# A change to a kernel

A Trainium2 kernel in raw Bass. Each change is traced through the code before it is run; then its result is given, and at the end why.

## The inputs

From the reference program:

~~~python
D_MODEL = 1024
BATCH = 1
SEQ = 256
DEPTH = 2
N_HEADS_MLA = 8
MLA_QK_NOPE = 64
MLA_QK_ROPE = 32
MLA_V = 64
MLA_Q_RANK = 768
MLA_KV_RANK = 256
MLA_QK = MLA_QK_NOPE + MLA_QK_ROPE
N_HEADS_SB = 8
SB_HEAD = 64
N_HEADS_MOBA = 8
MOBA_HEAD = 64
MOBA_BLOCK = 256
MOBA_TOPK = 3
MOBA_Q_CHUNK = 32
Q_BLOCK = 128
ROPE_THETA = 500000.0
PARTIAL_ROPE_DIM = MOBA_HEAD // 4
D_FF = 4 * D_MODEL
N_BRANCH = 3
EPS = 1e-6
NEG_INF = -1e30
W_MLA = N_HEADS_MLA * MLA_V
W_SB = N_HEADS_SB * SB_HEAD
W_MOBA = N_HEADS_MOBA * MOBA_HEAD
IN_SPLITS = (MLA_Q_RANK, MLA_KV_RANK, MLA_QK_ROPE, 3 * W_SB, 3 * W_MOBA, N_BRANCH * D_MODEL)
D_IN = sum(IN_SPLITS)
SPLIT_POINTS = [int(v) for v in np.cumsum(IN_SPLITS)[:-1]]
N_A_LAYERS = DEPTH // 2
N_B_LAYERS = DEPTH - N_A_LAYERS
N_DENSE = (DEPTH + 1) // 2
N_MOE = DEPTH // 2
ROPE_THETA_2 = 10000.0
LN_EPS = 1e-5
DN_ALPHA = (2.0 * DEPTH) ** 0.25
DN_BETA = (8.0 * DEPTH) ** -0.25
RET_HEADS = 4
RET_DK = D_MODEL // RET_HEADS
NSA_HEADS = 16
def setup_inputs(seed=0):
    out = dict(first_inputs(seed))
    for name, value in second_inputs(seed + 1).items():
        if name != "x":
            out[name + "_2"] = value
    return out
def setup_inputs(seed=0):
    import zlib
    import numpy as np
    out = dict(_drawn_inputs(seed))
    spreads = {}
    factors = {'norm1_g': 3.93,
     'q_norm_g': 8.0,
     'kv_norm_g': 8.0,
     'ret_gn_g_2': 17.796,
     'cmp_k_pe_2': 8.0,
     'cmp_k_w1_2': 2.858,
     'cmp_v_pe_2': 3.748}
    for name, (base, spread) in spreads.items():
        noise = np.random.default_rng([zlib.crc32(name.encode()), seed]).standard_normal(out[name].shape)
        drawn = base * np.exp(spread * noise) if base else spread * noise
        out[name] = __import__('jax').numpy.asarray(drawn.astype(out[name].dtype))
    for name, factor in factors.items():
        out[name] = (out[name] * factor).astype(out[name].dtype)
    return out
~~~

## The kernel

This version passes the check below. Parts that the changes do not touch are left out, as marked.

~~~python
from contextlib import ExitStack
import numpy as np
import concourse.bass as bass
from concourse import mybir
F32 = mybir.dt.float32
F32R = mybir.dt.float32r
BF16 = mybir.dt.bfloat16
I32 = mybir.dt.int32
ALU = mybir.AluOpType
ACT = mybir.ActivationFunctionType
AX = mybir.AxisListType.X
P = 128
S = 256
NT = S // P
# ... lines 15 to 19 left out
UROWS = 2
UCOLS = 512
USIZE = UROWS * UCOLS
KB = D // P
HD = 64
NH = 8
# ... lines 26 to 36 left out
NSA_H, NSA_G = 16, 4
CMP_LEN, CMP_STRIDE, N_CMP, CMP_HID = 32, 16, 15, 256
# ... lines 39 to 47 left out
    chunks, after, own = [(0, "b", i * 512, i * 512) for i in range(4)], [-2] * FIRST_MODS, [True] * FIRST_MODS
# ... lines 49 to 61 left out
MOD_CHUNKS, MOD_AFTER, MOD_OWN = modulation_schedule()
RAW_MODS = [m for m, own in enumerate(MOD_OWN) if not own]
# ... lines 64 to 70 stand in the diff
def mods_after(unit):
    return [m for m, after in enumerate(MOD_AFTER) if after == unit]
# ... lines 73 to 79 stand in the diff
                ("minus_from", P), ("minus", P), ("earlier", P), ("causal", 2 * P), ("iota", P),
                ("cmp_mask", 2 * N_CMP), ("cmp_valid", 2 * N_CMP), ("ret_cos", 2 * P), ("ret_sin", 2 * P),
# ... lines 82 to 86 left out
NCONST = _n
NFIRST = CONST_AT["minus_from"][0]
def shape_constants():
# ... lines 90 to 114 left out
    const = np.concatenate([np.asarray(parts[n], f) for n, _ in CONST_WIDTHS], axis=1)
# ... lines 116 to 123 left out
    def at(self, name, more=0):
        v = self.n.get(name, 0) + more
        for reg, stride in self.loops:
            if stride.get(name):
                v = reg * stride[name] + v
        return v
    def add(self, name, k=1):
        self.n[name] = self.n.get(name, 0) + k
# ... lines 132 to 153 left out
        unit = self.n["unit"] - 1
# ... lines 155 to 169 left out
    before, loops = dict(c.n), c.loops
# ... lines 171 to 183 left out
def program(nc, a, consts, decays, out):
    ctx = ExitStack()
    with ctx:
        def sb(name, shape, dt=F32):
            return ctx.enter_context(nc.sbuf_tensor(name, shape, dt))
        def sem(name):
            return ctx.enter_context(nc.semaphore(name))
# ... lines 191 to 193 left out
        const = sb("const", [P, NCONST])
# ... lines 195 to 201 left out
        mod_a = sb("mod_a", [P, 3 * D])
# ... lines 203 to 205 left out
        att = sb("att", [P, 6144])
# ... lines 207 to 216 left out
        ps = ctx.enter_context(nc.psum_tensor("ps", [P, 8, 512], F32))
        with ExitStack() as attentions:
            proj = attentions.enter_context(nc.sbuf_tensor("proj", [P, NT, 2560], F32))
            qT = attentions.enter_context(nc.sbuf_tensor("qT", [P, NH, S], F32))
            kT = attentions.enter_context(nc.sbuf_tensor("kT", [P, NH, S], F32))
# ... lines 222 to 230 left out
        def k_(name):
            return const[:, CONST_AT[name][0]:CONST_AT[name][1]]
# ... lines 233 to 244 left out
        job_ready = sem("job_ready")
        job_act = sem("job_act")
        job_dve = sem("job_dve")
        src_ready = sem("src_ready")
        vec_ready = sem("vec_ready")
        act_ready = sem("act_ready")
# ... lines 251 to 283 left out
        gates = mod_b[:, 0:2 * D].rearrange("p (t n) -> p t n", t=NT)
# ... lines 285 to 306 left out
        CW = NSA_G * N_CMP
# ... lines 308 to 311 left out
        cmp_hid = [att[0:CW, at:at + CMP_HID] for at in (2048, 0)]
        cmp_hidT = att[:, 2304:2304 + 2 * CW].rearrange("p (b n) -> p b n", b=2)
        cmp_hid_heads = att[:, 2560:2560 + 2 * NSA_H * N_CMP].rearrange("p (b n) -> p b n", b=2)
        cmp_w2 = mod_a[:, 0:256].rearrange("p (w b n) -> p w b n", w=2, b=2)
# ... lines 316 to 326 stand in the diff
        own_p = [att[:, i * 1024:(i + 1) * 1024] for i in range(2)]
        own_pT = [att[:, 3072 + i * 1024:3072 + (i + 1) * 1024] for i in range(2)]
# ... lines 329 to 344 left out
        def pe_program(pe, c):
            def clear(e):
                e.wait_ge(t_lo, c.at("t", 2))
                e.wait_ge(job_act, c.at("job_a", 1))
                e.wait_ge(job_dve, c.at("job_d", 1))
# ... lines 350 to 355 left out
            def unit(e, lhs, tiles, k0, banks, width, first, last, blocks=UROWS, at=0):
# ... lines 357 to 365 left out
                for t in range(tiles):
                    for j in range(blocks):
                        w = slice(j * USIZE // blocks, j * USIZE // blocks + width)
                        mm = e.matmul(ps[0:lhs[2], banks[t], at:at + width], lhs[0][:, k0 + j, t * P:t * P + lhs[2]],
                                      wlo[:, slot, w], start=False, stop=last and j == blocks - 1)
                mm.then_inc(unit_used, 1)
# ... lines 372 to 374 left out
            def half_unit(e, lhs, t, ahead, k0, bank, width, first, last, blocks=UROWS, at=0):
# ... lines 376 to 383 left out
                for j in range(blocks):
                    w = slice(j * USIZE // blocks, j * USIZE // blocks + width)
                    mm = e.matmul(ps[:, bank, at:at + width], lhs[0][:, k0 + j, t * P:(t + 1) * P], wlo[:, slot, w],
                                  start=False, stop=last and j == blocks - 1)
                return mm
            def by_tile(e, lhs, group, between={}, tell=False):
                for t in range(NT):
                    for i, (k0, banks, width, first, last, blocks, at) in enumerate(group):
                        for piece in between.get((t, i), ()):
                            piece(e)
                        mm = half_unit(e, lhs, t, i if t == 0 else 0, k0, banks[t], width, first, last, blocks, at)
# ... lines 395 to 558 left out
            def stick_sums(g):
                def piece(e):
                    source(e)
                    for b in range(2):
                        mm = e.matmul(ps[:, 4 + b, :], k_("minus_from"), stick_keep[g][:, b * 512:(b + 1) * 512],
                                      start=True, stop=g == 0)
                        if g:
                            at = (4 * b + 2 * g - 2) * P
                            past = stick_keep[0][:, at:at + 2 * P].rearrange("p (h k) -> p h k", h=2)
                            mm = e.matmul(ps[:, 4 + b, :].rearrange("p (h k) -> p h k", h=2)[:, :, P:S], k_("minus"), past,
                                          start=False, stop=True)
                    mm.then_inc(score_ready, 1)
                return piece
            def stick_outputs(v):
                def piece(e):
                    c.add("prob")
                    e.wait_ge(prob_ready, c.at("prob"))
                    for h in range(NH):
# ... lines 577 to 582 left out
                        mm = e.matmul(ps[:, 5, w], stick_p[0][:, at0:at0 + P], v(1, h), start=False, stop=True)
                    mm.then_inc(pv_ready, 1)
                return piece
            def own_scores(e, i):
# ... lines 587 to 595 left out
                for j in range(n):
                    place_ = j % 2 * per + j // 2
                    head = s * NH + h0 + bank_order(n)[place_]
                    rows_ = slice(head % 2 * HD, head % 2 * HD + HD)
                    at = place_ % per * P * (t + 1)
                    mm = e.matmul(ps[:, bank + j % 2, at:at + P * (t + 1)], qT[rows_, head // 2, t * P:(t + 1) * P],
                                  kT[rows_, kind * NSA_G + head // 4, 0:P * (t + 1)], start=False, stop=j >= n - 2)
                mm.then_inc(score_ready, 1)
# ... lines 604 to 612 left out
            def own_outputs(e, i):
                s, kind, t, h0, n = NSA_GROUPS[i]
                e.wait_ge(job_act, c.at("job_a", -1 if i < NSA_STEPS - 1 else 1))
                e.wait_ge(job_dve, c.at("job_d", -1 if i < NSA_STEPS - 1 else 1))
# ... lines 617 to 619 left out
                for place_, h in enumerate(bank_order(n)):
                    head = s * NH + h0 + h
                    at = (3 + 2 * kind) * 256 + head // 4 * HD
                    for b in range(t + 1):
                        w = slice((place_ * (t + 1) + b) * P, (place_ * (t + 1) + b + 1) * P)
                        mm = e.matmul(ps[:, 4 + t, (h0 + h) * HD:(h0 + h + 1) * HD], own_pT[i % 2][:, w],
                                      proj[:, b, at:at + HD], start=b == 0, stop=b == t)
                if h0 + n == NH:
# ... lines 628 to 638 stand in the diff
                for s in range(2):
                    def fill(e, bank):
# ... lines 641 to 650 left out
            def own_key_turns(kind):
                def piece(e):
                    source(e)
                    for g in range(0, NSA_G, 2):
                        def fill(e, bank):
                            for j in range(2):
                                for t in range(NT):
                                    at = (g + j) * P
                                    tr = e.transpose(ps[:, bank, (j * NT + t) * P:(j * NT + t + 1) * P],
                                                     key_twice[kind][:, t, at:at + P], ident)
                            return tr
                        side_job(e, fill)
                return piece
            def own_query_turns(first):
                def piece(e):
                    source(e)
                    for pair in range(first, first + 4, 2):
                        def fill(e, bank):
                            for j in range(2):
                                for t in range(NT):
                                    at = 1536 + (pair + j) * P
                                    tr = e.transpose(ps[:, bank, (j * NT + t) * P:(j * NT + t + 1) * P],
                                                     proj[:, t, at:at + P], ident)
                            return tr
# ... lines 675 to 695 stand in the diff
                    for i in range(2):
                        unit(e, lhs, tiles, 4 * i, (0, 1), wide, i == 0, i == 1, 4, part * wide)
# ... lines 698 to 711 left out
            def turn_hidden(e, kind):
                e.wait_ge(evac_dve, c.at("chunk", 2))
                if kind is RELU2:
                    e.wait_ge(job_dve, c.at("job_d", 1))
# ... lines 716 to 737 left out
            def mlp(e, src, lhs, hid, width, kind):
                wide, _, pair, tiles = kind
# ... lines 740 to 766 left out
                def at(w, *pieces):
                    c.weave.setdefault(base + SIDE + w, []).extend(pieces)
# ... lines 769 to 859 left out
            def retention(e):
                X, Y = (xh, xl, P), (yh, yl, P)
                values = c.n.get("unit", 0) + 16
                gated, projected = values + 16, values + 32
                def at(i, *pieces):
                    c.weave.setdefault(i, []).extend(pieces)
# ... lines 866 to 932 left out
            def sparse_attention(e):
                base, X = c.n.get("unit", 0), (xh, xl, P)
                def src(t, b):
                    return x[:, t, b * P:(b + 1) * P]
                def at(i, *pieces):
                    c.weave.setdefault(base + i, []).extend(pieces)
# ... lines 939 to 955 left out
                def hidden_turns(e):
# ... lines 957 to 964 left out
                def cmp_heads(e):
                    def keys(e, bank):
                        for b in range(2):
                            mm = e.matmul(ps[:, bank, 0:CW], cmp_w2_twice[:, b * P:(b + 1) * P], cmp_hidT[:, b, :],
                                          start=b == 0, stop=b == 1)
                        return mm
                    def values(e, bank):
                        for s in range(2):
                            for b in range(2):
                                mm = e.matmul(ps[0:CH, bank, s * HD:(s + 1) * HD], cmp_hid_heads[:, b, s * CH:(s + 1) * CH],
                                              cmp_w2[:, 1, b, :], start=b == 0, stop=b == 1)
                        return mm
                    e.wait_ge(job_act, c.at("job_a", 1))
                    e.wait_ge(job_dve, c.at("job_d", 1))
                    job(e, keys)
                    job(e, values)
                at(5, block_turns(1))
                at(6, block_turns(0))
                at(12, source)
# ... lines 984 to 991 stand in the diff
                        w = int(name == "v")
                        if name == "v" and i == 0:
                            source(e)
                        unit(e, (flat_h[w], flat_l[w], CW), 1, i * UROWS, (4 + w,), CMP_HID, i == 0, i == 7)
                        continue
                    if i == 0:
# ... lines 998 to 1005 stand in the diff
                turn(e, lambda t, b: work[:, t, b * P:(b + 1) * P], KB)
# ... lines 1007 to 1009 left out
            def experts(e):
# ... lines 1011 to 1020 left out
                def fill(e, bank):
                    n = 0
                    for b in range(KB):
                        for part, r in ((xh, router_h), (xh, router_l), (xl, router_h)):
                            mm = e.matmul(ps[0:N_EXP, bank, 0:S], r[:, b, :], part[:, b, :],
# ... lines 1026 to 1046 left out
                def gather(b):
                    def columns(half, part):
                        def fill(e, bank):
                            for j in range(4):
                                k = half * 4 + j
                                for t in range(NT):
                                    mm = e.matmul(ps[:, bank, j * P:(j + 1) * P], part[:, t, k * P:(k + 1) * P],
# ... lines 1054 to 1056 left out
                    def rows(t):
                        return lambda e: job(e, lambda e, bank: e.transpose(ps[:, bank, 0:P],
                                                                            onehot[b][:, t, :].bitcast(F32), ident))
# ... lines 1060 to 1145 left out
        def act_program(act, c):
            def split(e, ahead):
                slot, _ = c.slot(ahead)
                at, turn_ = c.raw_slot(ahead)
                src, ready = raw[:, at, :], raw_ready[at]
                if c.expert_slot(ahead):
                    at, turn_ = c.expert_slot(ahead)
                    src, ready = expert_raw[at], expert_ready[at]
                e.wait_ge(ready, turn_ * 16 + 16)
                e.wait_ge(unit_used, c.at("unit", ahead + 1))
                e.activation(whi[:, slot, :], src, ACT.Copy).then_inc(split_hi, 1)
# ... lines 1157 to 1208 left out
            def jobs(e, copies):
                for copy in copies:
                    side = c.parity("job")
                    c.add("job")
                    if side == 0:
                        e.wait_ge(job_ready, c.at("job"))
                        copy(e, 6).then_inc(job_act, 1)
            def plain(dst, src):
                return lambda e, bank: e.activation(dst, src(bank), ACT.Copy)
            def vec(e):
                c.add("vec")
                e.wait_ge(vec_ready, c.at("vec"))
# ... lines 1221 to 1267 left out
            def layer_norm_roots(e, units):
                pass_units(e, 1)
                ready_root(e)
                for t in range(NT):
                    vec(e)
                    e.activation(st[:, 8 + t:9 + t], st[:, t:t + 1], ACT.Sqrt).then_inc(act_ready, 1)
# ... lines 1274 to 1296 left out
            def stick_soft(g):
                def piece(e):
                    soft = stick_p[g]
                    c.add("score")
                    e.wait_ge(score_ready, c.at("score"))
                    e.activation(soft, scores_at, ACT.Abs)
                    e.drain().then_inc(act_ready, 1)
                    e.activation(soft, soft, ACT.Exp, scale=-1.0)
                    e.drain()
                    e.activation(soft, soft, ACT.Ln, bias=1.0).then_inc(act_ready, 1)
                return piece
            def stick_exponential(g):
                def piece(e):
                    c.add("score")
                    vec(e)
                    e.activation(stick_p[g], stick_lb, ACT.Exp).then_inc(prob_ready, 1)
                return piece
            def scaled_copies(dst, scale):
                def copy(h):
                    return lambda e, bank: e.activation(dst[:, h:h + 2, :], ps[:, bank, :].rearrange("p (h s) -> p h s", h=2),
# ... lines 1317 to 1327 stand in the diff
                    vec(e)
                    sc = ps[:, 2 * (i % 2):2 * (i % 2) + 2, :].rearrange("p b n -> p (b n)")
                    for place_, h in enumerate(bank_order(n)):
                        span = slice(place_ * w, (place_ + 1) * w)
                        ex = e.activation(own_p[i % 2][:, span], sc[:, span], ACT.Exp, scale=0.125,
                                          bias=nmax[:, at + place_:at + place_ + 1], accum_out=rsum[:, at + h:at + h + 1])
                    ex.then_inc(own_prob, 1)
# ... lines 1335 to 1346 stand in the diff
                e.wait_ge(unit_used, c.at("unit", RING))
                for t in range(tiles):
# ... lines 1349 to 1358 left out
            def mlp(e, hi, width, kind, end):
                steps, pair = width // kind[0], kind[2]
# ... lines 1361 to 1375 left out
            def layer(e, l):
                base = c.n.get("unit", 0)
                def at(w, *pieces):
                    c.weave.setdefault(base + SIDE + w, []).extend(pieces)
                def lat_squares(first, width, at_):
                    def piece(e):
# ... lines 1382 to 1389 left out
                        if at_:
                            r.then_inc(act_ready, 1)
# ... lines 1392 to 1394 left out
                def keys(t):
                    def piece(e):
# ... lines 1397 to 1401 left out
                        e.activation(dst, src, ACT.Copy).then_inc(key_ready, 1)
# ... lines 1403 to 1456 left out
            def retention(e):
                values = c.n.get("unit", 0) + 16
                gated, projected = values + 16, values + 32
                def at(i, *pieces):
                    c.weave.setdefault(i, []).extend(pieces)
# ... lines 1462 to 1486 left out
            def sparse_attention(e):
                base = c.n.get("unit", 0)
                def at(i, *pieces):
                    c.weave.setdefault(base + i, []).extend(pieces)
                def twice_values(e):
                    e.drain()
                    e.wait_ge(evac_dve, c.at("chunk", 2))
                    for t in range(NT):
                        src = proj[:, t, 256:512].rearrange("p (g r d) -> p g r d", g=NSA_G, r=1)
                        e.activation(work[:, t, 512:1024].rearrange("p (g r d) -> p g r d", g=NSA_G, r=2),
                                     src.broadcast_to([P, NSA_G, 2, HD]), ACT.Copy).then_inc(key_ready, 1)
                def rounded(w):
                    def piece(e):
                        vec(e)
                        e.activation(flat_h[w], flat[w], ACT.Copy).then_inc(act_ready, 1)
                    return piece
                def gelu(w):
                    def piece(e):
                        e.wait_ge(unit_used, c.at("unit", RING - 1))
                        e.activation(cmp_hid[w], ps[0:CW, 4 + w, 0:CMP_HID], ACT.Gelu_apprx_tanh).then_inc(hid_ready, 1)
                    return piece
                def heads(n):
                    return lambda e: jobs(e, own_head_turns(plain)[n:n + 2])
# ... lines 1510 to 1512 left out
                def router_rounded(e):
                    e.wait_ge(extra_small, 80)
                    e.activation(router_h, router, ACT.Copy).then_inc(act_ready, 1)
                at(4, twice_values)
                at(6, lambda e: jobs(e, [shift_copy(1, 0), None]))
                at(7, lambda e: jobs(e, [shift_copy(0, 0), None]))
                at(8, rounded(1))
                at(9, rounded(0))
                at(18, heads(4))
# ... lines 1522 to 1533 stand in the diff
                    at_, through = NSA_COLUMNS[name], c.at("unit", RING)
                    def evacuate(e, side=side, at_=at_, through=through):
                        e.wait_ge(unit_used, through)
                        read = sigmoids if at_ is None else copy_to(proj[:, 0, at_:at_ + 512])
# ... lines 1538 to 1545 left out
            def shift_copy(w, g):
                def copy(e, bank):
                    src = ps[:, bank, :].rearrange("p (g s) -> p g s", g=2)
                    e.activation(kv_shift[w][0:HD, g:g + 2, :], src[0:HD], ACT.Copy)
                    return e.activation(kv_shift[w][HD:P, g:g + 2, 0:S - 1], src[HD:P, :, 1:S], ACT.Copy)
                return copy
            def experts(e):
                turn_second(e)
                e.activation(xth, x[:, :, :], ACT.Copy).then_inc(act_ready, 1)
# ... lines 1555 to 1558 left out
                e.activation(rt[:, 0:16], rt[:, 0:16], ACT.Exp).then_inc(act_ready, 1)
# ... lines 1560 to 1562 left out
                def output(e):
                    e.wait_ge(unit_used, c.at("unit", RING))
                    for n in range(2):
                        e.activation(eh[:, n * 512:(n + 1) * 512], ps[:, 2 + n, :], ACT.Copy).then_inc(out_hi, 1)
# ... lines 1567 to 1591 left out
            act.activation(c_col[:, :], st[:, 16:24], ACT.Silu).then_inc(act_ready, 1)
            vec(act)
            act.activation(st[:, 32:128], st[:, 32:128], ACT.Sin).then_inc(act_ready, 1)
# ... lines 1595 to 1598 left out
            act.activation(st[:, 8:10], st[:, 0:2], ACT.Sqrt, bias=k_("eps"), scale=1.0 / D).then_inc(act_ready, 1)
# ... lines 1600 to 1625 left out
        def own_head_turns(plain):
            return [plain(dst[:, h:h + 2, :], lambda bank: ps[:, bank, :].rearrange("p (h s) -> p h s", h=2))
                    for dst in (kT, qT) for h in range(0, NH, 2)]
        def own_prob_turns(plain, i):
# ... lines 1630 to 1637 stand in the diff
                       for s in range(2) for t in range(NT)])
        vec_ready_last, last_root = sem("vec_ready_last"), sem("last_root")
        def dve_program(dve, c):
            def split(e, ahead):
                slot, _ = c.slot(ahead)
                src = expert_raw[c.expert_slot(ahead)[0]] if c.expert_slot(ahead) else raw[:, c.raw_slot(ahead)[0], :]
                e.wait_ge(split_hi, c.at("unit", ahead + 1))
                e.tensor_tensor(wlo[:, slot, :], src, whi[:, slot, :].bitcast(F32),
                                ALU.subtract).then_inc(split_lo, 1)
                if not c.loops and e is not SILENT:
                    for m in mods_after(c.n.get("unit", 0) + ahead):
                        add_modulation(e, m)
            def add_modulation(e, m):
# ... lines 1651 to 1658 left out
                for j in range(UROWS):
# ... lines 1660 to 1664 left out
                    else:
                        e.drain()
                        last = e.scalar_tensor_tensor(total, w[:, j, :], c_col[:, k:k + 1], total, ALU.mult, ALU.add)
                last.then_inc(mod_used, 1)
            def take_modulation(e):
# ... lines 1670 to 1674 left out
                e.tensor_tensor(buf[:, to:to + 512], ps[:, 7, :], buf[:, to:to + 512], ALU.add).then_inc(job_dve, 1)
# ... lines 1676 to 1725 left out
            def jobs(e, copies):
                for copy in copies:
                    side = c.parity("job")
                    c.add("job")
                    if side == 0:
                        c.add("job_a")
                    if side == 1:
                        e.wait_ge(job_ready, c.at("job"))
                        copy(e, 7).then_inc(job_dve, 1)
# ... lines 1735 to 1792 left out
            def row_over_heads(v, heads):
                return v.rearrange("p (o n) -> p o n", o=1).broadcast_to([P, heads, v.shape[-1]])
# ... lines 1795 to 1823 left out
                def copy(h):
                    return lambda e, bank: e.tensor_scalar(dst[:, h:h + 2, :], ps[:, bank, :].rearrange("p (h s) -> p h s", h=2),
                                                           scale, None, ALU.mult)
# ... lines 1827 to 1889 left out
                def at(w, *pieces):
                    c.weave.setdefault(base + SIDE + w, []).extend(pieces)
# ... lines 1892 to 1922 left out
                def key_rope(e):
                    rope_tiles(mb_qkv[:, :, 0:1024].rearrange("p t (h d) -> p t h d", h=2 * NH), 2 * NH, 8, cos_mb, sin_mb)
                    e.sem_inc(bias_used[0], 1)
                    to_pe(e)
# ... lines 1927 to 2185 left out
                def copy(dst):
                    return lambda e, b: e.tensor_copy(dst, ps[:, b + 1, :])
                values = c.n.get("unit", 0) + 16
                gated, projected = values + 16, values + 32
                def at(i, *pieces):
                    c.weave.setdefault(i, []).extend(pieces)
# ... lines 2192 to 2266 left out
            def act_copied(e):
                e.drain()
                e.wait_ge(job_act, c.at("job_a", 1))
            def shift_copy(w, g):
                def copy(e, bank):
                    src = ps[:, bank, :].rearrange("p (g s) -> p g s", g=2)
                    e.tensor_copy(kv_shift[w][0:HD, g:g + 2, :], src[0:HD])
                    return e.tensor_copy(kv_shift[w][HD:P, g:g + 2, 0:S - 1], src[HD:P, :, 1:S])
                return copy
            def sparse_attention(e):
                base = c.n.get("unit", 0)
                def at(i, *pieces):
                    c.weave.setdefault(base + i, []).extend(pieces)
                def rope_heads_of_tiles(first, wait=False, tell=False):
                    def piece(e):
                        if wait:
                            chunks_read_by_act(e)
                        src = proj[:, :, first:first + 256].rearrange("p t (h d) -> p t h d", h=4)
                        shape = [P, NT, 4, 32]
                        cos, sin = (k_(n).rearrange("p (t o d) -> p t o d", t=NT, o=1).broadcast_to(shape)
                                    for n in ("nsa_cos", "nsa_sin"))
                        t1, t2 = (mod_a[:, 2112 + i * 256:2368 + i * 256].rearrange("p (t h d) -> p t h d", t=NT, h=4)
                                  for i in range(2))
                        rope(e, src[:, :, :, 0:32], src[:, :, :, 32:64], cos, sin, t1, t2)
                        if tell:
                            to_pe(e)
                    return piece
                def twice(dst, first):
                    def piece(e):
                        for t in range(NT):
                            src = proj[:, t, first:first + 256].rearrange("p (g r d) -> p g r d", g=NSA_G, r=1)
                            e.tensor_copy(dst[:, t, 0:512].rearrange("p (g r d) -> p g r d", g=NSA_G, r=2),
                                          src.broadcast_to([P, NSA_G, 2, HD]))
                        to_pe(e)
                    return piece
                def small_weights(e):
# ... lines 2303 to 2308 stand in the diff
                        for b in range(2):
                            first = b * CMP_STRIDE
                            src = kv_shift[w][:, :, first:first + N_CMP * CMP_STRIDE]
# ... lines 2312 to 2323 left out
                def heads(n):
                    return lambda e: jobs(e, own_head_turns(plain)[n:n + 2])
                def values(e, bank):
# ... lines 2327 to 2332 left out
                def value_heads(e, bank):
# ... lines 2334 to 2347 left out
                at(18, heads(4), rope_heads_of_tiles(2048, True))
                at(21, rope_heads_of_tiles(2304, tell=True))
                at(24, heads(6))
# ... lines 2351 to 2366 stand in the diff
                    at_, through = NSA_COLUMNS[name], c.at("unit", RING)
                    def evacuate(e, side=side, at_=at_, through=through):
# ... lines 2369 to 2371 left out
                        e.wait_ge(unit_used, through)
                        copy_to(proj[:, 1, at_:at_ + 512])(e, 2 * side).then_inc(evac_dve, 1)
# ... lines 2374 to 2381 stand in the diff
                    return e.scalar_tensor_tensor(x[:, :, 0:512], x[:, :, 0:512], ALPHA, ps[:, b:b + 2, :], ALU.mult, ALU.add)
                chunk(e, D, read)
                half_moments(e, 0)
                side = c.parity("chunk")
                layer_norm_ahead_of_experts(e, 4, lambda t, n: ps[:, 2 * side + t, :])
# ... lines 2387 to 2399 stand in the diff
                e.drain()
                e.tensor_tensor(whole, whole, over_heads(fac[:, 0:32], 32, N_CMP), ALU.subtract)
                to_act(e)
            def cmp_weights(e):
                from_act(e)
                for t in range(NT):
                    e.tensor_tensor(cmp_p[:, t], cmp_p[:, t],
                                    row_over_heads(k_("cmp_valid")[:, t * N_CMP:(t + 1) * N_CMP], NSA_H), ALU.mult)
                e.drain()
                whole = cmp_p.rearrange("p t h n -> p (t h) n")
                e.tensor_reduce(fac[:, 0:32], whole, AX, ALU.add)
                e.drain()
                e.tensor_scalar(fac[:, 0:32], fac[:, 0:32], 1e-30, None, ALU.max)
                e.drain()
                e.reciprocal(fac[:, 0:32], fac[:, 0:32])
                e.drain()
                f = fac[:, 0:32].rearrange("p (t h) -> p t h", t=NT)
                e.tensor_tensor(f, f, nsa_gate.rearrange("p t (h k) -> p t h k", k=3)[:, :, :, 0], ALU.mult)
# ... lines 2418 to 2424 stand in the diff
                    e.wait_ge(score_ready, c.at("score"))
                    sc = ps[:, 2 * (i % 2):2 * (i % 2) + 2, :].rearrange("p b n -> p (b n)").rearrange("p (h k) -> p h k", h=n)
# ... lines 2427 to 2448 left out
                for i in range(NSA_STEPS + 3):
# ... lines 2450 to 2463 stand in the diff
                pass_units(e, 1)
# ... lines 2465 to 2618 left out
            def first_sums(e, m, half):
                total = mod_sum[:, half, :]
                e.wait_ge(first_ready[m], 16)
                for j in range(UROWS):
# ... lines 2623 to 2625 left out
                    else:
                        e.drain()
                        last = e.scalar_tensor_tensor(total, w, c_col[:, k:k + 1], total, ALU.mult, ALU.add)
# ... lines 2629 to 2681 left out
        def sp_program(sp, c):
            def load(e, src):
                slot, _ = c.raw_slot()
                if c.loops:
                    e.wait_ge(split_lo, c.at("unit", 1))
                else:
                    buffer_free(e, c.n.get("unit", 0) + mods_through(c.n.get("unit", 0) - 1))
                dst = raw[:, slot, :]
                if len(src.shape) == 3:
                    dst = dst.rearrange("p (j n) -> p j n", j=src.shape[1])[:, :, 0:src.shape[2]]
                e.dma_start(dst, src).then_inc(raw_ready[slot], 16)
                c.add("unit")
                if not c.loops and e is not SILENT:
                    unit = c.n["unit"] - 1
                    for m in mods_after(unit):
                        if not MOD_OWN[m]:
                            load_modulation(e, m)
                    for m in mods_after(unit - 1):
                        if MOD_OWN[m]:
                            load_own_modulation(e, m)
# ... lines 2702 to 2724 left out
            def rows(w, at, blocks=UROWS):
                return w[bass.ds(at, blocks * P), :].rearrange("(j p) n -> p j n", p=P)
# ... lines 2727 to 2810 left out
            sp.dma_start(const[:, 0:NFIRST], consts[:, 0:NFIRST]).then_inc(const_ready, 16)
# ... lines 2812 to 2815 left out
            for i, m in enumerate(FIRST_LOADS):
                sp.dma_start(first_raw[m], ada_rows(m)).then_inc(first_ready[m], 16)
                if i == 7:
                    sp.dma_start(x[:, :, :], a["x"].rearrange("o (t p) n -> p (o t) n", p=P)).then_inc(x_ready, 16)
            sp.wait_ge(raw_cleared, 1)
# ... lines 2821 to 2825 left out
            for kg, n in RET_OUT + [(kg, n) for n in range(2) for kg in (6, 7)]:
                load(sp, tile(a["ret_w_out_2"][0], n, kg, 8))
# ... lines 2828 to 2834 stand in the diff
                    load(sp, tile(a["nsa_w_kv_2"], NSA_COLUMNS[name] // 512, i))
                else:
                    load(sp, tile(a["nsa_w_q_2"][0], NSA_COLUMNS[name] // 512 - 3, i))
# ... lines 2838 to 2841 left out
            sp.wait_ge(x_done, 1)
            sp.dma_start(rows_out[:, 0, :], x[:, 0, :]).then_inc(stored, 16)
            for h in range(2):
                sp.wait_ge(x_done, 2 + h)
                sp.dma_start(rows_out[:, 1, h * 512:(h + 1) * 512], x[:, 1, h * 512:(h + 1) * 512]).then_inc(stored, 16)
            sp.wait_ge(stored, 48)
        def pool_program(pool, c):
# ... lines 2849 to 2885 left out
            pool.dma_start(const[:, NFIRST:], consts[:, NFIRST:]).then_inc(tables_ready, 16)
# ... lines 2887 to 2890 left out
            for i in range(4):
                after(pool, gain_a_used, "ga")
                if i == 0:
                    pool.dma_start(mod_a[:, 0:1024], decays).then_inc(extra_ready, 16)
                    pool.dma_start(mod_a[:, 1024:3072], broadcast(a["ret_gn_g_2"][0], 2048)).then_inc(extra_ready, 16)
# ... lines 2896 to 2944 left out
    const, decay = shape_constants()
# ... lines 2946 to 2959 left out
~~~

## The check

Each version is built for the chip and then run in the instruction-level simulator with its race detector on. The run must end, and the outputs must be finite and agree with the reference within bounds. A version can fail by a data race, a semaphore race, a deadlock, NaN or inf, wrong values, a read of memory that it has not written, or a refusal by the build. The simulator fills memory that was never written with NaN and refuses most reads of bytes that still belong to an earlier tile.

## Change 1, to the kernel above

~~~diff
--- before.py
+++ after.py
@@ -64,7 +64,7 @@
 OWN_MODS = [m for m, own in enumerate(MOD_OWN) if own and m >= FIRST_MODS]
 RAW_OF_MOD = {m: MOD_AFTER[m] + 1 + i for i, m in enumerate(RAW_MODS)}
 MOD_OF_RAW = {r: m for m, r in RAW_OF_MOD.items()}
-FIRST_EXPERT_UNIT = 482
+FIRST_EXPERT_UNIT = 479
 FIRST_EXPERT_RAW = FIRST_EXPERT_UNIT + len(RAW_MODS)
 def mods_through(unit):
     return sum(MOD_AFTER[m] <= unit for m in RAW_MODS)
@@ -73,7 +73,7 @@
 HEAD_GROUPS = [(0, 0, NH), (1, 0, NH // 2), (1, NH // 2, NH // 2)]
 NSA_UNITS = [(name, int(i)) for name, i in (u.split(".") for u in (
     "kv0.0 kv0.1 kv0.2 kv0.3 q0.0 q0.1 q0.2 q0.3 q1.0 q1.1 v.0 v.1 q1.2 v.2 v.3 q1.3 v.4 v.5 kv1.0 v.6 v.7 kv1.1 k.0 k.1 "
-    "kv1.2 k.2 k.3 kv1.3 k.4 kv2.0 k.5 kv2.1 kv2.2 kv2.3 k.6 k.7 gates.0 gates.1 gates.2 gates.3").split())]
+    "kv1.2 k.2 k.3 kv1.3 k.4 k.5 gates.0 k.6 k.7 kv2.0 kv2.1 kv2.2 kv2.3").split())]
 NSA_COLUMNS = {"kv0": 0, "kv1": 512, "kv2": 1024, "q0": 1536, "q1": 2048, "gates": None}
 TWO_PI = 2.0 * np.pi
 CONST_WIDTHS = [("ident", P), ("ones", P), ("inv_mla", 16), ("inv_mb", 8), ("eps", 1),
@@ -316,11 +316,11 @@
         pe_col = mod_a[:, 256:288].rearrange("p (w b) -> p w b", w=2)
         router = mod_a[:, 512:576].rearrange("p (k n) -> p k n", k=KB)
         nsa_gate = mod_a[:, 1024:1120].rearrange("p (t n) -> p t n", t=NT)
-        kc = mod_a[:, 1280:1280 + CW]
+        kc = mod_a[:, 1280:1280 + 2 * CW].rearrange("p (g o n) -> p g o n", g=NSA_G, o=2)
         cmp_p = mod_a[:, 1408:1408 + NT * NSA_H * N_CMP].rearrange("p (t h n) -> p t h n", t=NT, h=NSA_H)
         fac = mod_a[:, 2048:2112]
         cmp_w2_twice = mod_a[:, 576:832]
-        key_twice = [att[:, at:at + 1024].rearrange("p (t n) -> p t n", t=NT) for at in (3072, 4096)]
+        key_twice = [att[:, at:at + 1024].rearrange("p (t n) -> p t n", t=NT) for at in (3072,)] + [proj[:, :, 1536:2048]]
         CH = NH * N_CMP
         cmp_pT = [att[0:CH, 2560 + s * S:2560 + (s + 1) * S] for s in range(2)]
         cmp_v = [att[0:CH, 5120 + s * 512:5120 + (s + 1) * 512] for s in range(2)]
@@ -628,11 +628,10 @@
                     mm.then_inc(pv_ready, 1)
             def cmp_scores(e):
                 for t in range(NT):
-                    for h in range(NSA_H):
-                        rows_ = slice(h % 2 * HD, h % 2 * HD + HD)
-                        at = (t * NH + h // 2) * N_CMP
-                        mm = e.matmul(ps[:, 4 + h % 2, at:at + N_CMP], qT[rows_, h // 2, t * P:(t + 1) * P],
-                                      kc[rows_, h // 4 * N_CMP:(h // 4 + 1) * N_CMP], start=True, stop=True)
+                    for pair in range(NH):
+                        at = (t * NH + pair) * 2 * N_CMP
+                        mm = e.matmul(ps[:, 4, at:at + 2 * N_CMP], qT[:, pair, t * P:(t + 1) * P],
+                                      kc[:, pair // 2].rearrange("p o n -> p (o n)"), start=True, stop=True)
                 mm.then_inc(score_ready, 1)
             def cmp_outputs(e):
                 source(e)
@@ -675,21 +674,20 @@
                         side_job(e, fill)
                 return piece
             def own_attention(e):
+                clear(e)
+                cmp_scores(e)
                 chunks_read(e)
-                e.wait_ge(job_act, c.at("job_a"))
-                e.wait_ge(job_dve, c.at("job_d"))
                 for i in range(NSA_STEPS + 2):
                     if i < NSA_STEPS:
                         own_scores(e, i)
-                    if i == 0:
-                        clear(e)
-                        cmp_scores(e)
                     if i == 2:
                         cmp_outputs(e)
                     if 0 < i <= NSA_STEPS:
                         own_turns(e, i - 1)
                     if i > 1:
                         own_outputs(e, i - 2)
+                    if i == 2:
+                        own_key_turns(1)(e)
             def step_in(e, lhs, kind, part, pieces={}):
                 wide, _, _, tiles = kind
                 if kind is SWIGLU:
@@ -984,8 +982,8 @@
                 at(17, own_query_turns(0))
                 at(23, own_query_turns(4))
                 at(32, own_key_turns(0))
-                at(37, own_key_turns(1), hidden_turns)
-                at(39, cmp_heads)
+                at(34, hidden_turns)
+                at(35, cmp_heads)
                 first_chunk(e, src, X)
                 for name, i in NSA_UNITS[4:]:
                     if name in ("v", "k"):
@@ -998,8 +996,12 @@
                         side = c.parity("chunk")
                         e.wait_ge(evac_act, c.at("chunk", 1))
                         e.wait_ge(evac_dve, c.at("chunk", 1))
-                    unit(e, X, NT, i * UROWS, (2 * side, 2 * side + 1), 48 if name == "gates" else UCOLS, i == 0, i == 3)
-                    if i == 3:
+                    banks = (2 * side, 2 * side + 1)
+                    if name == "gates":
+                        unit(e, X, NT, 0, banks, 48, True, True, KB)
+                    else:
+                        unit(e, X, NT, i * UROWS, banks, UCOLS, i == 0, i == 3)
+                    if i == 3 or name == "gates":
                         c.add("chunk")
                 own_attention(e)
                 source(e)
@@ -1317,11 +1319,9 @@
                                                         ACT.Copy, scale=scale)
                 return lambda e: jobs(e, [copy(h) for h in range(0, 4, 2)])
             def own_attention(e):
-                jobs(e, cmp_heads(plain))
-                def cmp_exponentials():
-                    c.add("score")
-                    vec(e)
-                    e.activation(cmp_p, cmp_p, ACT.Exp).then_inc(act_ready, 1)
+                c.add("score")
+                vec(e)
+                e.activation(cmp_p, cmp_p, ACT.Exp).then_inc(act_ready, 1)
                 def exponentials(i):
                     s, kind, t, h0, n = NSA_GROUPS[i]
                     at, w = kind * 16 + t * NH + h0, P * (t + 1)
@@ -1335,12 +1335,12 @@
                 for i in range(NSA_STEPS + 1):
                     if i < NSA_STEPS:
                         exponentials(i)
-                    if i == 0:
-                        cmp_exponentials()
                     if i == 2:
                         jobs(e, cmp_jobs(plain))
                     if i > 0:
                         jobs(e, own_prob_turns(plain, i - 1))
+                    if i == 2:
+                        jobs(e, own_head_turns(plain)[2:4])
                 c.add("score", NSA_STEPS)
             def activate(e, kind, bank=0):
                 wide, tiles = kind[0], kind[3]
@@ -1522,12 +1522,13 @@
                 at(21, gelu(1))
                 at(24, heads(6))
                 at(33, heads(0))
-                at(36, gelu(0))
-                at(38, heads(2), lambda e: jobs(e, hidden_heads(plain)))
+                at(33, gelu(0))
+                at(35, lambda e: jobs(e, hidden_heads(plain)))
+                at(36, lambda e: jobs(e, cmp_heads()))
                 at(30, router_rounded)
                 for name, i in NSA_UNITS:
                     pass_units(e, 1, {0: [turn_second]} if name == "kv0" and i == 0 else {})
-                    if name in ("v", "k") or i < 3:
+                    if name in ("v", "k") or i < 3 and name != "gates":
                         continue
                     side = c.parity("chunk")
                     c.add("chunk")
@@ -1630,8 +1631,13 @@
             return [plain(own_pT[i % 2][:, half * 512:(half + 1) * 512], lambda bank: ps[:, bank, :]) for half in range(2)]
         def hidden_heads(copy):
             return [copy(cmp_hidT, lambda bank: ps[:, bank, 0:2 * CW].rearrange("p (b n) -> p b n", b=2)), None]
-        def cmp_heads(copy):
-            return [copy(kc, lambda bank: ps[:, bank, 0:CW]), None]
+        def cmp_heads():
+            def copy(e, bank):
+                for o in range(2):
+                    rows_ = slice(o * HD, (o + 1) * HD)
+                    r = e.activation(kc[rows_, :, o, :], ps[rows_, bank, 0:CW].rearrange("p (g n) -> p g n", g=NSA_G), ACT.Copy)
+                return r
+            return [copy, None]
         def cmp_jobs(plain):
             return ([plain(cmp_pT[s], lambda bank: ps[0:CH, bank, 0:S]) for s in range(2)]
                     + [plain(work[:, t, s * 512:(s + 1) * 512], lambda bank: ps[:, bank, :])
@@ -2303,6 +2309,7 @@
                     e.wait_ge(extra_small, 80)
                     e.tensor_copy(cmp_w2_twice.rearrange("p (b r d) -> p b r d", b=2, r=2),
                                   cmp_w2[:, 0].rearrange("p b (r d) -> p b r d", r=1).broadcast_to([P, 2, 2, HD]))
+                    e.tensor_scalar(mod_a[:, 1280:1280 + 2 * CW], const[:, 0:2 * CW], 0.0, None, ALU.mult)
                 def windows(w):
                     def piece(e):
                         act_copied(e)
@@ -2351,16 +2358,15 @@
                 at(29, rope_heads_of_tiles(512, True))
                 at(30, twice(key_twice[0], 512))
                 at(33, heads(0))
-                at(34, rope_heads_of_tiles(1024, True))
-                at(35, twice(key_twice[1], 1024))
-                at(38, heads(2), lambda e: jobs(e, [None, value_heads]))
+                at(35, lambda e: jobs(e, [None, value_heads]))
+                at(36, lambda e: jobs(e, [None, values]))
                 def router_remainder(e):
                     from_act(e)
                     e.tensor_tensor(router_l, router, router_h.bitcast(F32), ALU.subtract)
                 at(31, router_remainder)
                 for name, i in NSA_UNITS:
                     pass_units(e, 1, {0: [turn_second]} if name == "kv0" and i == 0 else {})
-                    if name in ("v", "k") or i < 3:
+                    if name in ("v", "k") or i < 3 and name != "gates":
                         continue
                     side = c.parity("chunk")
                     c.add("chunk")
@@ -2374,8 +2380,7 @@
                     c.pending = evacuate
                 c.pending(e)
                 c.pending = None
-                jobs(e, [None, values])
-                own_attention(e)
+                own_attention(e, rope_heads_of_tiles(1024, True), twice(key_twice[1], 1024))
                 to_pe(e)
                 turn(e, yh, yl, KB)
                 def read(e, b):
@@ -2387,13 +2392,10 @@
             def cmp_scores(e):
                 c.add("score")
                 e.wait_ge(score_ready, c.at("score"))
-                n = NH * N_CMP
+                n = NSA_H * N_CMP
                 for t in range(NT):
-                    for odd in range(2):
-                        sc = ps[:, 4 + odd, t * n:(t + 1) * n].rearrange("p (h k) -> p h k", h=NH)
-                        e.scalar_tensor_tensor(cmp_p[:, t].rearrange("p (h o) n -> p h o n", o=2)[:, :, odd], sc, 0.125,
-                                               row_over_heads(k_("cmp_mask")[:, t * N_CMP:(t + 1) * N_CMP], NH),
-                                               ALU.mult, ALU.add)
+                    e.scalar_tensor_tensor(cmp_p[:, t], ps[:, 4, t * n:(t + 1) * n].rearrange("p (h k) -> p h k", h=NSA_H), 0.125,
+                                           row_over_heads(k_("cmp_mask")[:, t * N_CMP:(t + 1) * N_CMP], NSA_H), ALU.mult, ALU.add)
                 e.drain()
                 whole = cmp_p.rearrange("p t h n -> p (t h) n")
                 e.tensor_reduce(fac[:, 0:32], whole, AX, ALU.max)
@@ -2418,7 +2420,8 @@
                 e.drain()
                 e.tensor_tensor(whole, whole, over_heads(fac[:, 0:32], 32, N_CMP), ALU.mult)
                 to_pe(e)
-            def own_attention(e):
+            def own_attention(e, key_rope, key_twice_):
+                cmp_scores(e)
                 def greatest(i):
                     s, kind, t, h0, n = NSA_GROUPS[i]
                     c.add("score")
@@ -2450,14 +2453,17 @@
                     if i < NSA_STEPS:
                         greatest(i)
                     if i == 0:
-                        cmp_scores(e)
+                        cmp_weights(e)
                     if i == 1:
-                        cmp_weights(e)
+                        key_rope(e)
                     if i == 2:
+                        key_twice_(e)
                         jobs(e, cmp_jobs(plain))
                         act_copied(e)
                     if 0 < i <= NSA_STEPS:
                         jobs(e, own_prob_turns(plain, i - 1))
+                    if i == 2:
+                        jobs(e, own_head_turns(plain)[2:4])
                     if i > 2 and (i - 3) % 3 != 1:
                         output(i - 3)
             def experts(e):
@@ -2828,7 +2834,7 @@
             mlp(sp, a["ffn_w_in_2"][0], a["ffn_w_out_2"][0], D_FF2, SWIGLU)
             for name, i in NSA_UNITS:
                 if name == "gates":
-                    load(sp, rows(a["nsa_w_gates"], i * UROWS * P))
+                    load(sp, rows(a["nsa_w_gates"], 0, KB))
                 elif name in ("v", "k"):
                     load(sp, rows(a[f"cmp_{name}_w1_2"], i * UROWS * P)[:, :, 0:CMP_HID])
                 elif name[:2] == "kv":
~~~

### Trace

1. The diff, in order.
   - `FIRST_EXPERT_UNIT` goes from 482 to 479. `NSA_UNITS` puts one gates unit before kv2.
   - `kc` becomes [P, 4, 2, 15] in `mod_a` 1280 to 1399. `key_twice[1]` moves from `att` 4096 to `proj` 1536:2048.
   - PE `cmp_scores` uses pairs of heads, in bank 4 only.
   - PE `own_attention` starts with `clear` and `cmp_scores`, loses two job waits, and runs `own_key_turns(1)` at i == 2.
   - PE weave: `hidden_turns` at 34, `cmp_heads` at 35. Gates run as one unit of KB blocks.
   - ACT: compressed exponentials come first; `own_head_turns(plain)[2:4]` is copied at i == 2; weave indices move. `cmp_heads` writes two row halves.
   - DVE zeroes `kc`, reads bank 4 only, and does the second key rope and doubling at i == 1 and i == 2.
   - SP loads the gates with `rows(..., 0, KB)`.

2. Unit count. The first row of `NSA_UNITS` holds 24. The old second row held 16 (total 40); the new one holds kv1.2, k.2, k.3, kv1.3, k.4, k.5, gates.0, k.6, k.7 and four kv2 units, 13 (total 37). 482 − 3 = 479, so the constant agrees.

3. Gates. SP forms a [P, 8, 128] view and fills 48 columns of each block. PE uses `j * USIZE // blocks`, so j = 0, 1, 7 read 0:48, 128:176 and 896:944 of the slot, with `lhs[0][:, 0 + j]`. Eight blocks of 128 rows cover 1024 rows. `i == 3 or name == "gates"` advances the chunk on PE, and both evacuators skip `i < 3 and name != "gates"`. Chunk order is kv0, q0, q1, kv1, gates, kv2 on all three. The counts match.

4. Compressed keys. Is `kc` fully written before the matmul? DVE multiplies `const[:, 0:120]`, identity entries, by 0.0, which writes all 120 columns. ACT then fills rows 0:64 at o = 0 and rows 64:128 at o = 1. Column 1400 is below `cmp_p` at 1408, and `cmp_p` ends at 1888. The operands are SBUF for DVE and PSUM to SBUF for ACT, both legal.
   In `cmp_scores`, t = 0, pair 0 writes columns 0:30; t = 1, pair 7 writes 450:480, inside 512. The zero half separates the two heads, `pair // 2` equals head // 4, and the DVE view with h = 16 reads heads in order. PE `clear` waits for the job copies first. Values are right.

5. Bank 4. `gelu(0)` reads it at 33, after k.7 at index 32, the same gap as the old 35 and 36. `own_outputs(0)` at i == 2 overwrites it; DVE read the scores before `cmp_weights` reached `to_pe`, and PE `cmp_outputs` does `source(e)` before `own_outputs`. That question closes.

6. Order of the side jobs. Near the end of the units, PE issues key turns 0 at 32, hidden turns at 34, heads at 35. ACT copies at 33, 35, 36, and so does DVE. At i == 2 PE issues `cmp_outputs`, `own_turns(1)`, `own_key_turns(1)`; ACT and DVE take `cmp_jobs`, `own_prob_turns(1)`, `[2:4]`. DVE's `to_pe` order (`cmp_weights`, then `twice`) matches PE's two `source` calls. No deadlock shows. The score count is also equal: DVE and ACT each take the compressed score before group 0.

7. `key_twice[1]` in q0's columns. `own_query_turns(0)` at 17 reads 1536:2048, and its copies precede i == 2 by many jobs, so the overwrite is safe. The rope temporaries at `mod_a` 2112 to 2623 miss `fac`, which ends at 2112.

8. The moved copy into `kT`. `own_head_turns(plain)[2:4]` is the pair h = 4, 6 of `kT`: it writes `kT[:, 4:6]` and `kT[:, 6:8]`. The reader is `kT[rows_, kind * NSA_G + head // 4, ...]`, so kind 1 reads indices 4 to 7. Formerly these were copied at 38, and PE `cmp_heads` at 39 waited on `job_act` and `job_dve` before any `own_scores`. What covers them now?
   At i == 2 PE ends with `own_key_turns(1)(e)`: two jobs, each a transpose into a job bank. The next PE instructions are `own_scores(e, 3)`. The visible part of that function has only matmuls; lines 587 to 595 are left out and unchanged.

9. Is group 3 of kind 1? The `NSA_GROUPS` line is left out. The tuple is `s, kind, t, h0, n`, with three head groups per pair. `rsum` is indexed by `kind * 16 + t * NH + h0`, without s. DVE runs `greatest(i)` and only later `output(i - 3)`; ACT's `exponentials(i)` may run as soon as `greatest(i)` ends. If kind were the outer loop, group 3 would have the same columns as group 0, and its `accum_out` could overwrite sums that the output of group 0 seems to need. With s outermost, columns repeat after six groups. So kind 0 appears to take 0 to 2 and kind 1 to start at 3, though hidden lines could alter that.

10. Orders at group 3. The heads are 0 to 7 of s = 0, so it reads `kT[:, 4]` and `kT[:, 5]`, written by the first key job. The second job uses the other bank and need not wait for the first's copy. Reuse of score banks 2 and 3 needs the exponentials of group 1, which ACT issues at its step 1, before the `kT` copy of step 2. The visible job wait in `own_outputs(e, 1)` comes after `own_scores(3)`. Removing `e.wait_ge(job_act, c.at("job_a"))` took no later wait away by itself, but nothing printed replaces the old order for `kT`. The Trainium skill's architecture page says engines run in parallel and meet only through semaphores, so PE may read before the copying engine writes.

11. Weighing. Gates, block-diagonal keys, job order and bank 4 close. The open place is `own_scores(3)` reading `kT[:, 4:6]` right after the transposes are issued, with no printed wait on their copy. A race detector would report that before the values matter. The doubt lies in the left-out `NSA_GROUPS` order: with kind outermost, group 6 would be the first reader and later job waits would cover it. Hidden waits in `own_scores` could also close it. The forecast is a data race on `kT`.

Verdict before the run: it fails with a data race (chance of passing: 42 in 100).

### Result

The version failed with a data race.

~~~text
RaceCondition: Single-core race (core 0)
WRITE(kT) without proper synchronization with prior op READ(kT) which is PE instruction #7313, but this WRITE is only synchronized with PE instructions through #7304.
Prior Instruction I-10592 :  PE Matmult out=[dt.float32@ps_set+1152:[[4096, 128], [1, 128]]] in=[dt.float32@kT_set+1024:[[2048, 64], [1, 128]], dt.float32@qT_set+256:[[2048, 64], [1, 128]]] start_tensor_calc=False stop_tensor_calc=False tile_size=(64, 128) tile_position=(0, 0) 
Current Instruction I-16498 : ACT Activation wait:S[job_ready]>=97 out=[dt.float32@kT_set+1024:[[2048, 128], [1, 512]]] in=[dt.float32@ps_set+3072:[[4096, 128], [1, 512]], 0, 1, 0] func=ActivationFunctionType.Copy  update:S[job_act]++1
~~~

## Trying a fix

Steps 8 and 10 found it: `kT_set+1024` is `kT[:, 4:6]`, PE #7313 is a kind 1 score matmul, and the ACT copy behind `job_ready` 97 is synchronized only through PE #7304. PE needs waits for both key copies, ACT's and DVE's, before the next `own_scores`.

~~~diff
--- before.py
+++ after.py
@@ -689,4 +689,6 @@
                     if i == 2:
                         own_key_turns(1)(e)
+                        e.wait_ge(job_act, c.at("job_a", 1))
+                        e.wait_ge(job_dve, c.at("job_d", 1))
             def step_in(e, lhs, kind, part, pieces={}):
                 wide, _, _, tiles = kind
~~~

The waits use the same counts as `clear`, so they likely cover every job issued, including the copies into `kT[:, 4:6]` and `kT[:, 6:8]`. A cycle is the new risk, but both copiers reach these jobs at i == 2 needing scores only through group 2, already issued. A later fault in the moved rope temporaries or reused projection columns could still show. Passing is likely. Chance of passing: 84 in 100.

The patched version passed the check.

The run confirms that the two waits after `own_key_turns(1)(e)` close the race and bring no deadlock; it was not run on a chip. The try asked for waits on both copies before the next `own_scores`, which is more than the fault needs: group 3 reads only `kT[:, 4:6]`, which ACT copies, so only the `job_act` wait must stand there. The `job_dve` wait could stand later, before the first kind 1 group with s = 1; no run tested that. That the counts reach these two copies rests on the left-out lines that issue the jobs; the message and the passing run bear it out for the ACT copy.

## Why change 1 failed

A matmul that reads a tile copied by another engine must be ordered after the copy, by a wait on the copying engine's semaphore or by a chain of waits that leads back to the copy. The rule comes from the code and the Trainium skill's architecture page: engines run in parallel and meet only through semaphores. Before the change, `cmp_heads` at 39 waited on `job_act` and `job_dve` after these copies. On a chip PE could multiply by what `kT[:, 4:6]` held before the copy, so harm is possible; not run.

The trace in hindsight. The forecast was right, by the right cause. Step 8 decided it, with step 10, which named `kT[:, 4]`, the reported index; both hold. Recounted: 24 + 13 = 37 units, k.7 at index 32, columns up to 480, rope temporaries up to 2623. Step 9 rested on a guess about the left-out `NSA_GROUPS`, and step 10 on the hidden lines of `own_scores`. The result settles both: group 3 is kind 1 with s = 0 and t = 0, and no hidden wait covers the copy. No second fault showed; steps 3 to 7 closed their places, and the patched version keeps those lines and passes.

To carry over. When a transpose and its copy to SBUF move into a loop, find the first later matmul that reads the copied tile, and check that a wait on the semaphore of the engine that copies it, or a chain of waits that leads back to that copy, lies between; a wait further down the same trip comes too late.
